# A change to a kernel

A Trainium2 kernel in Tile for eight cores. Each change is traced through the code before it is run; then its result is given, and at the end why.

## The inputs

From the reference program:

~~~python
D_MODEL = 1024
BATCH = 1
SEQ = 256
DEPTH = 1
HEAD_DIM = 64
MOBA_HEADS = D_MODEL // 128
MOBA_WIDTH = MOBA_HEADS * HEAD_DIM
DIFF_HEADS = D_MODEL // 256
DIFF_QK_WIDTH = DIFF_HEADS * 2 * HEAD_DIM
DIFF_VDIM = 2 * HEAD_DIM
DIFF_WIDTH = DIFF_HEADS * DIFF_VDIM
MIX_WIDTH = MOBA_WIDTH + DIFF_WIDTH
IN_WIDTH = 4 * MOBA_WIDTH + 2 * DIFF_QK_WIDTH + 2 * DIFF_WIDTH
MOBA_BLOCK = 256
MOBA_TOPK = 3
MOBA_QCHUNK = 32
DIFF_QBLOCK = 128
NORM_EPS = 1e-6
NEG_INF = -1e30
kernel_name = "hymba_moba_diffattn_alibi_block"
_drawn_inputs = setup_float32
def setup_float32(seed: int = 0) -> dict:
    key = jax.random.key(0)
    ks = jax.random.split(key, 13)
    f32 = jnp.float32
    nrm = lambda k, shape: jax.random.normal(k, shape, dtype=f32)
    return {
        "x": nrm(ks[0], (BATCH, SEQ, D_MODEL)),
        "norm_g": 1.0 + 0.02 * nrm(ks[1], (DEPTH, D_MODEL)),
        "w_in": nrm(ks[2], (DEPTH, D_MODEL, IN_WIDTH)) * D_MODEL ** -0.5,
        "moba_q_norm": 1.0 + 0.02 * nrm(ks[3], (DEPTH, HEAD_DIM)),
        "moba_k_norm": 1.0 + 0.02 * nrm(ks[4], (DEPTH, HEAD_DIM)),
        "diff_q_norm": 1.0 + 0.02 * nrm(ks[5], (DEPTH, HEAD_DIM)),
        "diff_k_norm": 1.0 + 0.02 * nrm(ks[6], (DEPTH, HEAD_DIM)),
        "lambda_q1": 0.1 * nrm(ks[7], (DEPTH, HEAD_DIM)),
        "lambda_k1": 0.1 * nrm(ks[8], (DEPTH, HEAD_DIM)),
        "lambda_q2": 0.1 * nrm(ks[9], (DEPTH, HEAD_DIM)),
        "lambda_k2": 0.1 * nrm(ks[10], (DEPTH, HEAD_DIM)),
        "diff_subln": 1.0 + 0.02 * nrm(ks[11], (DEPTH, DIFF_VDIM)),
        "w_out": nrm(ks[12], (DEPTH, MIX_WIDTH, D_MODEL)) * MIX_WIDTH ** -0.5,
    }
def setup_float32(seed=0):
    import zlib
    import numpy as np
    out = dict(_drawn_inputs(seed))
    spreads = {}
    factors = {'norm_g': 4.009,
     'moba_q_norm': 8.0,
     'moba_k_norm': 8.0,
     'diff_q_norm': 8.0,
     'diff_k_norm': 8.0,
     'lambda_q1': 25.992,
     'lambda_k1': 40.624,
     'lambda_q2': 21.78,
     'lambda_k2': 32.977,
     'diff_subln': 24.467}
    for name, (base, spread) in spreads.items():
        noise = np.random.default_rng([zlib.crc32(name.encode()), seed]).standard_normal(out[name].shape)
        drawn = base * np.exp(spread * noise) if base else spread * noise
        out[name] = __import__('jax').numpy.asarray(drawn.astype(out[name].dtype))
    for name, factor in factors.items():
        out[name] = (out[name] * factor).astype(out[name].dtype)
    return out
def setup_inputs():
    return {k: jnp.asarray(v).astype(jnp.bfloat16) for k, v in setup_float32(0).items()}
~~~

## The kernel

This version passes the check below.

~~~python
import ml_dtypes
import numpy as np
import concourse.bass as bass
from concourse import mybir
BF = mybir.dt.bfloat16
F16 = mybir.dt.float16
F32 = mybir.dt.float32
F32R = mybir.dt.float32r
ALU = mybir.AluOpType
ACT = mybir.ActivationFunctionType
AX = mybir.AxisListType
ET = mybir.EngineType
GROUPS = [list(range(8))]
EPS = 1e-6
LAMBDA_INIT = 0.2
NEG = -1e30
WS = 16.0
def input_shard_spec():
    return {
        "w_in": (None, None, "core_a"),
        "w_out": (None, None, ("core_a", "core_b", "hbm")),
    }
def _core_table():
    rows = np.zeros((8, 128, 8), np.float32)
    for i in range(8):
        f, j = divmod(i, 4)
        if f == 0:
            s0, s1 = 2.0 ** -(2 * j + 1), 2.0 ** -(2 * j + 2)
        else:
            s0 = s1 = 2.0 ** (-2.0 * (j + 1))
        rows[i, :, 0] = f
        rows[i, :, 1] = 1 - f
        rows[i, :, 2] = s0
        rows[i, :, 3] = s1
        rows[i, :, 4] = f / 128.0
        rows[i, :, 5] = f * EPS + (1 - f)
        rows[i, :, 6] = (1 - f) * (1.0 + LAMBDA_INIT)
    return rows
def _ones_table():
    return np.repeat(np.repeat(_core_table()[:, :1, 4:5], 128, 1), 128, 2).astype(ml_dtypes.bfloat16)
def kernel(tc, ins, outs):
    nc = tc.nc
    table = nc.inline_tensor(_core_table(), name="core_table")
    ones_t = nc.inline_tensor(_ones_table(), name="ones_table")
    with (
        tc.sbuf_pool(name="sb", bufs=1) as sb,
        tc.psum_pool(name="ps", bufs=1) as ps,
        tc.manual_schedule(engines={ET.PE, ET.Activation, ET.DVE, ET.SP, ET.Pool}),
    ):
        _body(tc, nc, ins, outs, table, ones_t, sb, ps)
def _body(tc, nc, ins, outs, table, ones_t, sb, ps):
    x, w_in, w_out, out = ins["x"], ins["w_in"], ins["w_out"], outs[0]
    V, S, P, T = nc.vector, nc.scalar, nc.gpsimd, nc.tensor
    S.preload_act_table_set("natural_log_exp_and_others")
    x_sb = sb.tile([128, 2, 1024], BF, name="x_sb")
    for t in range(2):
        nc.sync.dma_start(out=x_sb[:, t, :], in_=x[0, t * 128:(t + 1) * 128, :])
    g8 = sb.tile([128, 8], BF, name="g8")
    nc.sync.dma_start(out=g8[:], in_=ins["norm_g"][0].rearrange("(p c) -> p c", c=8))
    lamv = sb.tile([128, 4, 64], BF, name="lamv")
    pid_a = S.partition_id()
    j_a = S.snap(pid_a % 4)
    pid_s = nc.sync.partition_id()
    j_s = nc.sync.snap(pid_s % 4)
    wv = w_in[0].rearrange("(p c) (s j e) -> p c s j e", c=8, s=4, j=4)
    wqk = sb.tile([128, 2, 8, 128], BF, name="wqk")
    wvg = sb.tile([128, 2, 8, 128], BF, name="wvg")
    def load_w(eng, j, s, dst, a=0, b=8):
        eng.dma_start(out=dst[:, a:b, :], in_=wv[:, a:b, s, bass.ds(j, 1), :].rearrange("p c o e -> p c (o e)"))
    for a in (0, 4):
        load_w(S, j_a, 1, wqk[:, 1, :, :], a, a + 4)
    for a in (0, 4):
        load_w(nc.sync, j_s, 0, wqk[:, 0, :, :], a, a + 4)
    ct = sb.tile([128, 8], F32, name="ct")
    nc.sync.dma_start(out=ct[:], in_=table[bass.ds(pid_s, 1), :, :].rearrange("o p k -> (o p) k"))
    for r, nm_ in enumerate(("lambda_q1", "lambda_k1", "lambda_q2", "lambda_k2")):
        nc.sync.dma_start(out=lamv[:, r, :], in_=ins[nm_][:, :].to_broadcast([128, 64]))
    for sl, d in ((3, 1), (2, 0)):
        for a in (0, 4):
            load_w(nc.sync, j_s, sl, wvg[:, d, :, :], a, a + 4)
    wo = sb.tile([128, 8, 128], BF, name="wo")
    ones = sb.tile([128, 128], BF, name="ones")
    nc.sync.dma_start(out=ones[:], in_=ones_t[bass.ds(pid_s, 1), :, :].rearrange("o p k -> (o p) k"))
    for a, b in ((0, 3), (3, 6), (6, 8)):
        nc.sync.dma_start(out=wo[:, a:b, :], in_=w_out[0, a * 128:b * 128, :].rearrange("(r p) e -> p r e", p=128))
    zero = sb.tile([128, 128], BF, name="zero")
    V.memset(zero[:], 0.0)
    rows = sb.tile([128, 128], BF, name="rows")
    V.memset(rows[:], 0.0)
    zwide = sb.tile([128, 512], BF, name="zwide")
    P.memset(zwide[:], 0.0)
    blk = sb.tile([128, 128], BF, name="blk")
    V.memset(blk[:], 0.0)
    V.memset(blk[0:64, 0:64], 1.0)
    V.memset(blk[64:128, 64:128], 1.0)
    one1 = sb.tile([128, 128], BF, name="one1")
    V.memset(one1[:], 1.0)
    pid_v = V.partition_id()
    o32 = sb.tile([128, 128], BF, name="o32")
    V.memset(o32[:], 1.0 / 32.0)
    ident = sb.tile([128, 128], F16, name="ident")
    P.memset(ident[:], 1.0)
    P.affine_select(out=ident[:], in_=ident[:], pattern=[[-1, 128]], compare_op=ALU.is_equal, fill=0.0, base=0, channel_multiplier=1)
    identb = sb.tile([128, 128], BF, name="identb")
    V.tensor_copy(identb[:], ident[:])
    for r, nm_ in enumerate(("moba_q_norm", "moba_k_norm", "diff_q_norm", "diff_k_norm")):
        P.dma_start(out=rows[r:r + 1, :].rearrange("o (h d) -> o h d", h=2), in_=ins[nm_][:, :].unsqueeze(1).to_broadcast([1, 2, 64]))
    P.dma_start(out=rows[4:5, :], in_=ins["diff_subln"][:, :])
    dist = sb.tile([128, 256], BF, name="dist")
    P.iota(dist[:], pattern=[[1, 256]], base=-128, channel_multiplier=-1, allow_small_or_imprecise_dtypes=True)
    P.affine_select(out=dist[:, 128:256], in_=dist[:, 128:256], pattern=[[-1, 128]], compare_op=ALU.is_ge, fill=NEG, base=0, channel_multiplier=1)
    slope = sb.tile([128, 2, 128], F16, name="slope")
    lj = sb.tile([128, 2, 64], F32, name="lj")
    ld = sb.tile([128, 2], F32, name="ld")
    le = sb.tile([128, 2], F32, name="le")
    lv = lamv[:].rearrange("p (h o) d -> p h o d", o=2)
    warm_ps = ps.tile([128, 128], F32, name="warm_ps", tag="E")
    def warm(n):
        for _ in range(n):
            T.matmul(warm_ps[:], zero[:], zero[:], start=True, stop=True)
    warm(22)
    sp = sb.tile([128, 2, 2], F32, name="sp")
    ms = sb.tile([128, 2], F32, name="ms")
    junk = sb.tile([128, 2, 1024], BF, name="junk")
    rstd = sb.tile([128, 2], F32, name="rstd")
    epsd = sb.tile([128, 2, 128], BF, name="epsd")
    xT = sb.tile([128, 8, 256], BF, name="xT")
    xg = sb.tile([128, 8, 256], BF, name="xg")
    xa_ps = [ps.tile([128, 4, 128], BF, name=f"xa_ps{t}", tag=f"A{t}") for t in range(2)]
    xb_ps = [ps.tile([128, 4, 128], BF, name=f"xb_ps{t}", tag=f"B{t}") for t in range(2)]
    g8f = sb.tile([128, 8], F32, name="g8f")
    g8w = sb.tile([128, 8], F32, name="g8w")
    wqkg = sb.tile([128, 2, 8, 128], F16, name="wqkg")
    TS = (slice(0, 128), slice(128, 256))
    CUT = (512, 560)
    def sumsq_act(t):
        S.activation(junk[:, t, 0:CUT[t]], x_sb[:, t, 0:CUT[t]], ACT.Square, scale=1.0 / 32.0, accum_out=sp[:, t, 0:1])
    def sumsq_dve(t):
        V.scalar_tensor_tensor(out=junk[:, t, CUT[t]:1024], in0=x_sb[:, t, CUT[t]:1024], scalar=1.0 / 1024.0, in1=x_sb[:, t, CUT[t]:1024],
                               op0=ALU.mult, op1=ALU.mult, accum_out=sp[:, t, 1:2])
    def x_transpose(t):
        xv = x_sb[:, t, :].rearrange("p (d c) -> p c d", c=8)
        for c in range(8):
            T.transpose((xa_ps if c < 4 else xb_ps)[t][:, c % 4, :], xv[:, c, :], identb[:])
    def w_act(s, c):
        S.activation(wqkg[:, s, c, :], wqk[:, s, c, :], ACT.Copy, scale=g8w[:, c:c + 1])
    def w_dve(s, c):
        V.tensor_scalar(out=wqkg[:, s, c, :], in0=wqk[:, s, c, :], scalar1=g8w[:, c:c + 1], scalar2=None, op0=ALU.mult)
    def w_pool(s, c):
        P.tensor_scalar(out=wqkg[:, s, c, :], in0=wqk[:, s, c, :], scalar1=g8w[:, c:c + 1], scalar2=1.0, op0=ALU.mult, op1=ALU.mult)
    def xg_act(c):
        S.activation(xg[:, c, :], xT[:, c, :], ACT.Copy, scale=g8f[:, c:c + 1])
    def xg_dve(c):
        V.tensor_scalar(out=xg[:, c, :], in0=xT[:, c, :], scalar1=g8f[:, c:c + 1], scalar2=None, op0=ALU.mult)
    def xg_pool(c):
        P.tensor_scalar(out=xg[:, c, :], in0=xT[:, c, :], scalar1=g8f[:, c:c + 1], scalar2=1.0, op0=ALU.mult, op1=ALU.mult)
    x_transpose(0)
    x_transpose(1)
    sumsq_act(0)
    sumsq_dve(0)
    V.tensor_scalar(out=g8w[:], in0=g8[:], scalar1=WS, scalar2=None, op0=ALU.mult)
    V.tensor_copy(g8f[:], g8[:])
    S.copy(xT[:, 0:4, TS[0]], xa_ps[0][:])
    V.tensor_copy(xT[:, 4:8, TS[0]], xb_ps[0][:])
    sumsq_act(1)
    sumsq_dve(1)
    S.copy(xT[:, 0:4, TS[1]], xa_ps[1][:])
    V.tensor_copy(xT[:, 4:8, TS[1]], xb_ps[1][:])
    w_pool(1, 0)
    w_pool(1, 1)
    w_dve(1, 2)
    w_dve(1, 3)
    w_pool(1, 4)
    w_act(1, 7)
    xg_act(0)
    w_dve(1, 5)
    V.scalar_tensor_tensor(out=ms[:], in0=sp[:, :, 0], scalar=EPS, in1=sp[:, :, 1], op0=ALU.add, op1=ALU.add)
    w_dve(1, 6)
    xg_pool(2)
    w_pool(0, 0)
    w_act(0, 1)
    for t in range(2):
        V.tensor_scalar(out=epsd[:, t, :], in0=identb[:], scalar1=ms[:, t:t + 1], scalar2=64.0 * EPS * WS * WS, op0=ALU.mult, op1=ALU.mult)
    w_dve(0, 2)
    w_dve(0, 3)
    small_ps = ps.tile([128, 5], F32, name="small_ps", tag="A1")
    k_ps = ps.tile([128, 256], F32, name="k_ps", tag="C")
    q_ps = [ps.tile([128, 128], F32, name=f"q_ps{t}", tag=f"B{t}") for t in range(2)]
    ssk_ps = ps.tile([128, 256], F32, name="ssk_ps", tag="A0")
    ssq_ps = [ps.tile([128, 128], F32, name=f"ssq_ps{t}", tag="DW"[t]) for t in range(2)]
    ssk, ssq = ssk_ps[:], (ssq_ps[0][:], ssq_ps[1][:])
    KORDER = (0, 1, 2, 3, 4, 7, 5, 6)
    QORDER = (2, 3, 1, 0, 6, 5, 7, 4)
    def proj_q(t, a, b):
        for c in QORDER[a:b]:
            T.matmul(q_ps[t][:], wqkg[:, 0, c, :], xT[:, c, TS[t]], start=(c == QORDER[0]), stop=(c == QORDER[-1]))
    def add_eps(dst, src):
        T.matmul(dst, one1[:], src, start=True, stop=False)
    s_ps = [[None, None], [None, None]]
    p_sb = [sb.tile([128, 2, 128 * (t + 1)], F16, name=f"p_sb{t}") for t in range(2)]
    def score_bias(t, c):
        s_ps[t][c] = ps.tile([128, 128 * (t + 1)], F32, name=f"s_ps{t}{c}", tag=("A1", "D", "W", "A0")[2 * t + c])
        T.matmul(s_ps[t][c][:], slope[:, c, :], dist[:, 128 - t * 128:256], start=True, stop=False)
    def score(t, c):
        kn = 128 * (t + 1)
        T.matmul(s_ps[t][c][:], qT[c * 64:(c + 1) * 64, TS[t]], kT[c * 64:(c + 1) * 64, 0:kn], start=False, stop=True)
    XORDER = (2, 0, 1, 7, 3, 4, 6, 5)
    def proj_v(t, a=0, b=8):
        for c in XORDER[a:b]:
            T.matmul(v_ps[t][:], xg[:, c, TS[t]], wvg[:, 0, c, :], start=(c == XORDER[0]), stop=(c == XORDER[-1]))
    cols = sb.tile([128, 5], F32, name="cols")
    gains = sb.tile([128, 4], F32, name="gains")
    gqk = sb.tile([128, 1], F32, name="gqk")
    hgain = sb.tile([128, 1], F32, name="hgain")
    sq = sb.tile([128, 2, 256], BF, name="sq")
    rs = sb.tile([128, 2, 256], F32, name="rs")
    kT = sb.tile([128, 256], F16, name="kT")
    qT = sb.tile([128, 256], F16, name="qT")
    nlam = sb.tile([128, 1], F32, name="nlam")
    inv = sb.tile([128, 1], F32, name="inv")
    al = sb.tile([128, 2], F32, name="al")
    oeps = sb.tile([128, 1], F32, name="oeps")
    identa = sb.tile([128, 2, 128], F16, name="identa")
    for c in KORDER:
        T.matmul(k_ps[:], wqkg[:, 1, c, :], xT[:, c, :], start=(c == KORDER[0]), stop=(c == KORDER[-1]))
    S.activation(sq[:, 1, :], k_ps[:], ACT.Square)
    add_eps(ssk, epsd[:])
    for t in range(2):
        add_eps(ssq[t], epsd[:, t, :])
    proj_q(0, 0, 4)
    proj_q(1, 0, 4)
    T.matmul(ssk, blk[:], sq[:, 1, :], start=False, stop=True)
    w_pool(0, 4)
    w_act(0, 5)
    S.activation(rstd[:], ms[:], ACT.Ln)
    S.activation(rstd[:], rstd[:], ACT.Exp, scale=-0.5)
    w_dve(0, 6)
    w_dve(0, 7)
    proj_q(0, 4, 8)
    T.matmul(small_ps[:, 0:5], rows[:], ident[:, 0:5], start=True, stop=True)
    proj_q(1, 4, 8)
    xr = sb.tile([128, 2, 128], BF, name="xr")
    xg_dve(1)
    V.scalar_tensor_tensor(out=lj[:], in0=lv[:, :, 0, :], scalar=ct[:, 0:1], in1=lv[:, :, 1, :], op0=ALU.mult, op1=ALU.mult)
    V.reduce_sum(ld[:], lj[:], axis=AX.X)
    V.tensor_copy(cols[:], small_ps[:, 0:5])
    xg_dve(7)
    V.scalar_tensor_tensor(out=gains[:, 0:1], in0=cols[:, 0:1], scalar=ct[:, 1:2], in1=cols[:, 1:2], op0=ALU.mult, op1=ALU.mult)
    V.scalar_tensor_tensor(out=gains[:, 1:2], in0=cols[:, 2:3], scalar=ct[:, 0:1], in1=cols[:, 3:4], op0=ALU.mult, op1=ALU.mult)
    for c in range(2):
        P.tensor_scalar(out=slope[:, c, :], in0=ident[:], scalar1=ct[:, 2 + c:3 + c], scalar2=1.0, op0=ALU.mult, op1=ALU.mult)
    rd = sb.tile([128, 2, 128], F16, name="rd")
    rb_ps = ps.tile([128, 256], F32, name="rb_ps", tag="E")
    rb = sb.tile([128, 256], F32, name="rb")
    for t in range(2):
        P.tensor_scalar(out=rd[:, t, :], in0=identb[:], scalar1=rstd[:, t:t + 1], scalar2=32.0, op0=ALU.mult, op1=ALU.mult)
    for c in (3, 4, 6):
        xg_pool(c)
    def ln_q(t):
        T.matmul(ssq[t], blk[:], sq[:, 0, TS[t]], start=False, stop=True)
        S.activation(rs[:, 0, TS[t]], ssq[t], ACT.Ln)
    def exp_q(t):
        S.activation(rs[:, 0, TS[t]], rs[:, 0, TS[t]], ACT.Exp, scale=-0.5)
    S.activation(rs[:, 1, :], ssk, ACT.Ln, scale=1.0 / 64.0)
    S.activation(sq[:, 0, TS[0]], q_ps[0][:], ACT.Square)
    S.activation(le[:], ld[:], ACT.Exp)
    S.activation(sq[:, 0, TS[1]], q_ps[1][:], ACT.Square)
    V.tensor_tensor(out=gqk[:], in0=gains[:, 0:1], in1=gains[:, 1:2], op=ALU.add)
    V.tensor_scalar(out=nlam[:], in0=le[:, 1:2], scalar1=le[:, 0:1], scalar2=-LAMBDA_INIT, op0=ALU.subtract, op1=ALU.add)
    V.tensor_scalar(out=inv[:], in0=nlam[:], scalar1=-1.0, scalar2=1.0, op0=ALU.mult, op1=ALU.max)
    S.activation(rs[:, 1, :], rs[:, 1, :], ACT.Exp, scale=-0.5)
    ln_q(0)
    ln_q(1)
    for t in range(2):
        exp_q(t)
    score_bias(0, 0)
    score_bias(1, 1)
    score_bias(0, 1)
    score_bias(1, 0)
    T.matmul(rb_ps[:], o32[:], rd[:], start=True, stop=True)
    V.scalar_tensor_tensor(out=kT[:], in0=k_ps[:], scalar=gqk[:, 0:1], in1=rs[:, 1, :], op0=ALU.mult, op1=ALU.mult)
    V.tensor_tensor(out=inv[:], in0=inv[:], in1=nlam[:], op=ALU.max)
    V.tensor_tensor(out=qT[:, TS[0]], in0=q_ps[0][:], in1=rs[:, 0, TS[0]], op=ALU.mult)
    V.tensor_tensor(out=qT[:, TS[1]], in0=q_ps[1][:], in1=rs[:, 0, TS[1]], op=ALU.mult)
    V.reciprocal(al[:, 0:1], inv[:])
    S.copy(rb[:], rb_ps[:])
    xg_act(5)
    v_ps = [ps.tile([128, 128], F32, name=f"v_ps{t}", tag=("E", "B1")[t]) for t in range(2)]
    for t, c in ((0, 0), (0, 1), (1, 0), (1, 1)):
        score(t, c)
    vs = sb.tile([128, 2, 258], BF, name="vs")
    vs_own = vs[:].rearrange("p t (h x) -> p t h x", x=129)[:, :, :, 0:128:2]
    vs_other = vs[:, :, 1:255].rearrange("p t (h x) -> p t h x", x=127)[:, :, :, 0:127:2]
    def v_own(t):
        src = v_ps[t][:].rearrange("p (h e) -> p h e", h=2)
        if t == 0:
            S.activation(vs_own[:, t], src, ACT.Copy, scale=rstd[:, t:t + 1])
        else:
            V.tensor_scalar(out=vs_own[:, t], in0=src, scalar1=rstd[:, t:t + 1], scalar2=None, op0=ALU.mult)
    def v_other(t):
        P.tensor_scalar(out=vs_other[:, t], in0=vs_own[:, t], scalar1=ct[:, 0:1], scalar2=1.0, op0=ALU.mult, op1=ALU.mult)
    nm = sb.tile([128, 2, 2], F32, name="nm")
    rsum = sb.tile([128, 2, 2], F32, name="rsum")
    dg = sb.tile([128, 2, 2, 128], F16, name="dg")
    def row_max(t, c):
        V.tensor_reduce(out=nm[:, t, c:c + 1], in_=s_ps[t][c][:], axis=AX.X, op=ALU.max, negate=True)
    def exp(t, c):
        S.activation(p_sb[t][:, c, :], s_ps[t][c][:], ACT.Exp, bias=nm[:, t, c:c + 1], accum_out=rsum[:, t, c:c + 1])
    def recip(t, c):
        V.reciprocal(rsum[:, t, c:c + 1], rsum[:, t, c:c + 1])
    def diagonal(t, c):
        if t == 0:
            P.tensor_scalar(out=dg[:, t, c, :], in0=identa[:, c, :], scalar1=rsum[:, t, c:c + 1], scalar2=1.0, op0=ALU.mult, op1=ALU.mult)
        else:
            V.tensor_scalar(out=dg[:, t, c, :], in0=identa[:, c, :], scalar1=rsum[:, t, c:c + 1], scalar2=None, op0=ALU.mult)
    pT0_ps = ps.tile([128, 2, 128], F32, name="pT0_ps", tag="B0")
    pT1_ps = [ps.tile([128, 2, 128], F32, name=f"pT1_ps{c}", tag=("D", "A1")[c]) for c in range(2)]
    pT = [sb.tile([128, 2, t + 1, 128], F16, name=f"pT{t}") for t in range(2)]
    def p_transpose(t, c):
        for kb in range(t + 1):
            dst = pT0_ps[:, c, :] if t == 0 else pT1_ps[c][:, kb, :]
            T.matmul(dst, p_sb[t][:, c, kb * 128:(kb + 1) * 128], dg[:, t, c, :], start=True, stop=True)
    g_ps = ps.tile([128, 256], F32, name="g_ps", tag="C")
    gn = sb.tile([128, 256], F32, name="gn")
    gm = sb.tile([128, 256], F32, name="gm")
    gs = sb.tile([128, 256], F32, name="gs")
    gh = sb.tile([128, 256], F32, name="gh")
    def proj_g(t):
        for c in range(8):
            T.matmul(g_ps[:, TS[t]], wvg[:, 1, c, :], xg[:, c, TS[t]], start=(c == 0), stop=(c == 7))
    row_max(0, 0)
    exp(0, 0)
    V.scalar_tensor_tensor(out=al[:, 1:2], in0=nlam[:], scalar=al[:, 0:1], in1=ct[:, 6:7], op0=ALU.mult, op1=ALU.add)
    for c in range(2):
        P.tensor_scalar(out=identa[:, c, :], in0=ident[:], scalar1=al[:, c:c + 1], scalar2=1.0, op0=ALU.mult, op1=ALU.mult)
    row_max(0, 1)
    exp(0, 1)
    row_max(1, 0)
    exp(1, 0)
    recip(0, 0)
    row_max(1, 1)
    exp(1, 1)
    recip(0, 1)
    proj_g(0)
    proj_g(1)
    P.tensor_scalar(out=gains[:, 2:3], in0=cols[:, 4:5], scalar1=ct[:, 0:1], scalar2=(1.0 - LAMBDA_INIT), op0=ALU.mult, op1=ALU.mult)
    P.tensor_tensor(out=oeps[:], in0=al[:, 0:1], in1=al[:, 0:1], op=ALU.mult)
    P.tensor_tensor(out=hgain[:], in0=gains[:, 2:3], in1=ct[:, 1:2], op=ALU.add)
    P.tensor_tensor(out=oeps[:], in0=oeps[:], in1=ct[:, 5:6], op=ALU.mult)
    diagonal(0, 0)
    diagonal(0, 1)
    V.tensor_tensor(out=gn[:], in0=g_ps[:], in1=rb[:], op=ALU.mult)
    recip(1, 0)
    V.tensor_scalar(out=gm[:], in0=gn[:], scalar1=-40.0, scalar2=None, op0=ALU.max)
    recip(1, 1)
    diagonal(1, 0)
    proj_v(0)
    v_own(0)
    v_other(0)
    S.activation(gm[:], gm[:], ACT.Exp, scale=-1.0)
    proj_v(1)
    p_transpose(0, 0)
    p_transpose(0, 1)
    S.copy(pT[0][:, :, 0, :], pT0_ps[:])
    diagonal(1, 1)
    v_own(1)
    v_other(1)
    P.tensor_scalar(out=gh[:], in0=gn[:], scalar1=hgain[:, 0:1], scalar2=1.0, op0=ALU.mult, op1=ALU.mult)
    p_transpose(1, 0)
    p_transpose(1, 1)
    S.activation(gm[:], gm[:], ACT.Ln, bias=1.0)
    V.tensor_copy(pT[1][:, 0, :, :], pT1_ps[0][:])
    V.tensor_copy(pT[1][:, 1, :, :], pT1_ps[1][:])
    V.tensor_copy(xr[:], x_sb[:, :, bass.ds(pid_v * 128, 128)])
    HALVES = (slice(0, 64), slice(64, 128))
    PIECES = [(t, r) for t in range(2) for r in HALVES]
    every = [sb.tile([128, 8, 64], BF, name=f"every{i}") for i in range(4)]
    yall = [sb.tile([128, 8, 128], BF, name=f"yall{t}") for t in range(2)]
    got = {}
    osq = sb.tile([128, 2, 128], BF, name="osq")
    og = sb.tile([128, 2, 128], F32, name="og")
    ors = sb.tile([128, 2, 128], F32, name="ors")
    mixT = [sb.tile([128, 64], BF, name=f"mixT{i}") for i in range(4)]
    y = [sb.tile([128, 128], BF, name=f"y{i}") for i in range(4)]
    oa_ps = [ps.tile([128, 128], F32, name=f"oa_ps{t}", tag=("A0", "B0")[t]) for t in range(2)]
    ov_ps = [ps.tile([128, 128], F32, name=f"ov_ps{t}", tag=("W", "E")[t]) for t in range(2)]
    os_ps = [ps.tile([128, 128], F32, name=f"os_ps{t}", tag=("C", "B1")[t]) for t in range(2)]
    y_ps = [ps.tile([128, 128], F32, name=f"y_ps{i}", tag=("D", "A1", "A0", "C")[i]) for i in range(4)]
    def values(t):
        n = 2 * (t + 1)
        for dst in (oa_ps[t], ov_ps[t]):
            for i in range(n):
                c, kb = i // (t + 1), i % (t + 1)
                T.matmul(dst[:], vs[:, kb, c:256:2], pT[t][:, c, kb, :], start=(i == 0), stop=(i == n - 1))
        S.activation(osq[:, t, :], oa_ps[t][:], ACT.Square)
    def sub_ln(t):
        S.activation(ors[:, t, :], os_ps[t][:], ACT.Ln, bias=oeps[:, 0:1])
    def sub_exp(t):
        S.activation(ors[:, t, :], ors[:, t, :], ACT.Exp, scale=-0.5)
    def gated(t):
        V.tensor_tensor(out=og[:, t, :], in0=ov_ps[t][:], in1=gs[:, TS[t]], op=ALU.mult)
    def mix(t):
        for i in (2 * t, 2 * t + 1):
            r = PIECES[i][1]
            V.tensor_tensor(out=mixT[i][:], in0=og[:, t, r], in1=ors[:, t, r], op=ALU.mult)
            got[i] = cc.remote_dma_broadcast_einops(every[i][:], mixT[i][:], remote_sem=cc.sems[i], repeat="R p f -> S p R f")
    with tc.collective(replica_groups=GROUPS, shared_outs=[b[:] for b in every + yall], sems=8) as cc:
        values(0)
        S.activation(gm[:], gm[:], ACT.Exp, scale=-1.0)
        for t in range(2):
            V.tensor_tensor(out=gs[:, TS[t]], in0=gh[:, TS[t]], in1=gm[:, TS[t]], op=ALU.mult)
        T.matmul(os_ps[0][:], ones[:], osq[:, 0, :], start=True, stop=True)
        sub_ln(0)
        values(1)
        sub_exp(0)
        T.matmul(os_ps[1][:], ones[:], osq[:, 1, :], start=True, stop=True)
        gated(0)
        mix(0)
        gated(1)
        sub_ln(1)
        sub_exp(1)
        mix(1)
        for i, (t, r) in enumerate(PIECES):
            T.matmul(y_ps[i][r, :], ident[:, r], xr[:, t, :], start=True, stop=False)
        warm_ps = ps.tile([128, 512], F32, name="warm2_ps", tag="B0")
        for _ in range(4):
            T.matmul(warm_ps[:], zero[:], zwide[:], start=True, stop=True)
        for i, (t, r) in enumerate(PIECES):
            cc.wait_inc(cc.sems[i], got[i], acquire=[every[i][:]])
            for k in range(8):
                T.matmul(y_ps[i][r, :], every[i][:, k, :], wo[:, k, :], start=False, stop=(k == 7))
            S.copy(y[i][r, :], y_ps[i][r, :])
            got[4 + i] = cc.remote_dma_broadcast_einops(yall[t][r], y[i][r, :], remote_sem=cc.sems[4 + i], repeat="R p f -> S p R f")
        for i, (t, r) in enumerate(PIECES):
            cc.wait_inc(cc.sems[4 + i], got[4 + i], acquire=[yall[t][r]])
    for t in range(2):
        for r in (slice(0, 48), slice(48, 128)):
            nc.sync.dma_start(out=out[0, t * 128 + r.start:t * 128 + r.stop, :], in_=yall[t][r].rearrange("p r e -> p (r e)"))
~~~

## The check

Each version is built for the chip and then run in the instruction-level simulator with its race detector on. The run must end, and the outputs must be finite and agree with the reference within bounds. A version can fail by a data race, a semaphore race, a deadlock, NaN or inf, wrong values, a read of memory that it has not written, or a refusal by the build. The simulator fills memory that was never written with NaN and refuses most reads of bytes that still belong to an earlier tile. Tile gives a tile its slot at its first write; tiles of one tag take their slots in the order in which the code first writes them, while other ready work may be reordered; a deadlock over slots is found when the kernel is built.

## Change 1, to the kernel above

~~~diff
--- before.py
+++ after.py
@@ -21,7 +21,7 @@
         "w_out": (None, None, ("core_a", "core_b", "hbm")),
     }
 def _core_table():
-    rows = np.zeros((8, 128, 8), np.float32)
+    rows = np.zeros((8, 128, 9), np.float32)
     for i in range(8):
         f, j = divmod(i, 4)
         if f == 0:
@@ -35,6 +35,8 @@
         rows[i, :, 4] = f / 128.0
         rows[i, :, 5] = f * EPS + (1 - f)
         rows[i, :, 6] = (1 - f) * (1.0 + LAMBDA_INIT)
+        rows[i, 0:4, 7] = (1 - f, f, 0, 0)
+        rows[i, 0:4, 8] = (0, 0, f * (1.0 - LAMBDA_INIT), 1 - f)
     return rows
 def _ones_table():
     return np.repeat(np.repeat(_core_table()[:, :1, 4:5], 128, 1), 128, 2).astype(ml_dtypes.bfloat16)
@@ -71,7 +73,7 @@
         load_w(S, j_a, 1, wqk[:, 1, :, :], a, a + 4)
     for a in (0, 4):
         load_w(nc.sync, j_s, 0, wqk[:, 0, :, :], a, a + 4)
-    ct = sb.tile([128, 8], F32, name="ct")
+    ct = sb.tile([128, 9], F32, name="ct")
     nc.sync.dma_start(out=ct[:], in_=table[bass.ds(pid_s, 1), :, :].rearrange("o p k -> (o p) k"))
     for r, nm_ in enumerate(("lambda_q1", "lambda_k1", "lambda_q2", "lambda_k2")):
         nc.sync.dma_start(out=lamv[:, r, :], in_=ins[nm_][:, :].to_broadcast([128, 64]))
@@ -85,8 +87,9 @@
         nc.sync.dma_start(out=wo[:, a:b, :], in_=w_out[0, a * 128:b * 128, :].rearrange("(r p) e -> p r e", p=128))
     zero = sb.tile([128, 128], BF, name="zero")
     V.memset(zero[:], 0.0)
-    rows = sb.tile([128, 128], BF, name="rows")
-    V.memset(rows[:], 0.0)
+    rows = sb.tile([4, 2, 128], BF, name="rows")
+    V.memset(rows[:], 1.0)
+    rprod = sb.tile([4, 128], F32, name="rprod")
     zwide = sb.tile([128, 512], BF, name="zwide")
     P.memset(zwide[:], 0.0)
     blk = sb.tile([128, 128], BF, name="blk")
@@ -103,9 +106,9 @@
     P.affine_select(out=ident[:], in_=ident[:], pattern=[[-1, 128]], compare_op=ALU.is_equal, fill=0.0, base=0, channel_multiplier=1)
     identb = sb.tile([128, 128], BF, name="identb")
     V.tensor_copy(identb[:], ident[:])
-    for r, nm_ in enumerate(("moba_q_norm", "moba_k_norm", "diff_q_norm", "diff_k_norm")):
-        P.dma_start(out=rows[r:r + 1, :].rearrange("o (h d) -> o h d", h=2), in_=ins[nm_][:, :].unsqueeze(1).to_broadcast([1, 2, 64]))
-    P.dma_start(out=rows[4:5, :], in_=ins["diff_subln"][:, :])
+    for r, k, nm_ in ((0, 0, "moba_q_norm"), (0, 1, "moba_k_norm"), (1, 0, "diff_q_norm"), (1, 1, "diff_k_norm")):
+        P.dma_start(out=rows[r:r + 1, k, :].rearrange("o (h d) -> o h d", h=2), in_=ins[nm_][:, :].unsqueeze(1).to_broadcast([1, 2, 64]))
+    P.dma_start(out=rows[2:3, 0, :], in_=ins["diff_subln"][:, :])
     dist = sb.tile([128, 256], BF, name="dist")
     P.iota(dist[:], pattern=[[1, 256]], base=-128, channel_multiplier=-1, allow_small_or_imprecise_dtypes=True)
     P.affine_select(out=dist[:, 128:256], in_=dist[:, 128:256], pattern=[[-1, 128]], compare_op=ALU.is_ge, fill=NEG, base=0, channel_multiplier=1)
@@ -183,7 +186,7 @@
         V.tensor_scalar(out=epsd[:, t, :], in0=identb[:], scalar1=ms[:, t:t + 1], scalar2=64.0 * EPS * WS * WS, op0=ALU.mult, op1=ALU.mult)
     w_dve(0, 2)
     w_dve(0, 3)
-    small_ps = ps.tile([128, 5], F32, name="small_ps", tag="A1")
+    small_ps = ps.tile([128, 2], F32, name="small_ps", tag="A1")
     k_ps = ps.tile([128, 256], F32, name="k_ps", tag="C")
     q_ps = [ps.tile([128, 128], F32, name=f"q_ps{t}", tag=f"B{t}") for t in range(2)]
     ssk_ps = ps.tile([128, 256], F32, name="ssk_ps", tag="A0")
@@ -208,10 +211,7 @@
     def proj_v(t, a=0, b=8):
         for c in XORDER[a:b]:
             T.matmul(v_ps[t][:], xg[:, c, TS[t]], wvg[:, 0, c, :], start=(c == XORDER[0]), stop=(c == XORDER[-1]))
-    cols = sb.tile([128, 5], F32, name="cols")
-    gains = sb.tile([128, 4], F32, name="gains")
-    gqk = sb.tile([128, 1], F32, name="gqk")
-    hgain = sb.tile([128, 1], F32, name="hgain")
+    cols = sb.tile([128, 2], F32, name="cols")
     sq = sb.tile([128, 2, 256], BF, name="sq")
     rs = sb.tile([128, 2, 256], F32, name="rs")
     kT = sb.tile([128, 256], F16, name="kT")
@@ -237,16 +237,15 @@
     w_dve(0, 6)
     w_dve(0, 7)
     proj_q(0, 4, 8)
-    T.matmul(small_ps[:, 0:5], rows[:], ident[:, 0:5], start=True, stop=True)
     proj_q(1, 4, 8)
+    T.matmul(small_ps[:], rprod[:], ct[0:4, 7:9], start=True, stop=True)
     xr = sb.tile([128, 2, 128], BF, name="xr")
-    xg_dve(1)
+    V.tensor_tensor(out=rprod[:], in0=rows[:, 0, :], in1=rows[:, 1, :], op=ALU.mult)
     V.scalar_tensor_tensor(out=lj[:], in0=lv[:, :, 0, :], scalar=ct[:, 0:1], in1=lv[:, :, 1, :], op0=ALU.mult, op1=ALU.mult)
     V.reduce_sum(ld[:], lj[:], axis=AX.X)
-    V.tensor_copy(cols[:], small_ps[:, 0:5])
+    xg_dve(1)
+    V.tensor_copy(cols[:], small_ps[:])
     xg_dve(7)
-    V.scalar_tensor_tensor(out=gains[:, 0:1], in0=cols[:, 0:1], scalar=ct[:, 1:2], in1=cols[:, 1:2], op0=ALU.mult, op1=ALU.mult)
-    V.scalar_tensor_tensor(out=gains[:, 1:2], in0=cols[:, 2:3], scalar=ct[:, 0:1], in1=cols[:, 3:4], op0=ALU.mult, op1=ALU.mult)
     for c in range(2):
         P.tensor_scalar(out=slope[:, c, :], in0=ident[:], scalar1=ct[:, 2 + c:3 + c], scalar2=1.0, op0=ALU.mult, op1=ALU.mult)
     rd = sb.tile([128, 2, 128], F16, name="rd")
@@ -265,9 +264,9 @@
     S.activation(sq[:, 0, TS[0]], q_ps[0][:], ACT.Square)
     S.activation(le[:], ld[:], ACT.Exp)
     S.activation(sq[:, 0, TS[1]], q_ps[1][:], ACT.Square)
-    V.tensor_tensor(out=gqk[:], in0=gains[:, 0:1], in1=gains[:, 1:2], op=ALU.add)
     V.tensor_scalar(out=nlam[:], in0=le[:, 1:2], scalar1=le[:, 0:1], scalar2=-LAMBDA_INIT, op0=ALU.subtract, op1=ALU.add)
     V.tensor_scalar(out=inv[:], in0=nlam[:], scalar1=-1.0, scalar2=1.0, op0=ALU.mult, op1=ALU.max)
+    V.tensor_tensor(out=inv[:], in0=inv[:], in1=nlam[:], op=ALU.max)
     S.activation(rs[:, 1, :], rs[:, 1, :], ACT.Exp, scale=-0.5)
     ln_q(0)
     ln_q(1)
@@ -278,11 +277,11 @@
     score_bias(0, 1)
     score_bias(1, 0)
     T.matmul(rb_ps[:], o32[:], rd[:], start=True, stop=True)
-    V.scalar_tensor_tensor(out=kT[:], in0=k_ps[:], scalar=gqk[:, 0:1], in1=rs[:, 1, :], op0=ALU.mult, op1=ALU.mult)
-    V.tensor_tensor(out=inv[:], in0=inv[:], in1=nlam[:], op=ALU.max)
+    V.scalar_tensor_tensor(out=kT[:], in0=k_ps[:], scalar=cols[:, 0:1], in1=rs[:, 1, :], op0=ALU.mult, op1=ALU.mult)
+    V.reciprocal(al[:, 0:1], inv[:])
     V.tensor_tensor(out=qT[:, TS[0]], in0=q_ps[0][:], in1=rs[:, 0, TS[0]], op=ALU.mult)
     V.tensor_tensor(out=qT[:, TS[1]], in0=q_ps[1][:], in1=rs[:, 0, TS[1]], op=ALU.mult)
-    V.reciprocal(al[:, 0:1], inv[:])
+    V.scalar_tensor_tensor(out=al[:, 1:2], in0=nlam[:], scalar=al[:, 0:1], in1=ct[:, 6:7], op0=ALU.mult, op1=ALU.add)
     S.copy(rb[:], rb_ps[:])
     xg_act(5)
     v_ps = [ps.tile([128, 128], F32, name=f"v_ps{t}", tag=("E", "B1")[t]) for t in range(2)]
@@ -330,7 +329,6 @@
             T.matmul(g_ps[:, TS[t]], wvg[:, 1, c, :], xg[:, c, TS[t]], start=(c == 0), stop=(c == 7))
     row_max(0, 0)
     exp(0, 0)
-    V.scalar_tensor_tensor(out=al[:, 1:2], in0=nlam[:], scalar=al[:, 0:1], in1=ct[:, 6:7], op0=ALU.mult, op1=ALU.add)
     for c in range(2):
         P.tensor_scalar(out=identa[:, c, :], in0=ident[:], scalar1=al[:, c:c + 1], scalar2=1.0, op0=ALU.mult, op1=ALU.mult)
     row_max(0, 1)
@@ -343,9 +341,7 @@
     recip(0, 1)
     proj_g(0)
     proj_g(1)
-    P.tensor_scalar(out=gains[:, 2:3], in0=cols[:, 4:5], scalar1=ct[:, 0:1], scalar2=(1.0 - LAMBDA_INIT), op0=ALU.mult, op1=ALU.mult)
     P.tensor_tensor(out=oeps[:], in0=al[:, 0:1], in1=al[:, 0:1], op=ALU.mult)
-    P.tensor_tensor(out=hgain[:], in0=gains[:, 2:3], in1=ct[:, 1:2], op=ALU.add)
     P.tensor_tensor(out=oeps[:], in0=oeps[:], in1=ct[:, 5:6], op=ALU.mult)
     diagonal(0, 0)
     diagonal(0, 1)
@@ -365,7 +361,7 @@
     diagonal(1, 1)
     v_own(1)
     v_other(1)
-    P.tensor_scalar(out=gh[:], in0=gn[:], scalar1=hgain[:, 0:1], scalar2=1.0, op0=ALU.mult, op1=ALU.mult)
+    P.tensor_scalar(out=gh[:], in0=gn[:], scalar1=cols[:, 1:2], scalar2=1.0, op0=ALU.mult, op1=ALU.mult)
     p_transpose(1, 0)
     p_transpose(1, 1)
     S.activation(gm[:], gm[:], ACT.Ln, bias=1.0)
~~~

### Trace

1. The diff, hunk by hunk.
 - `_core_table` widens to 9 columns; columns 7 and 8 are filled on partitions 0 to 3.
 - `ct` becomes [128, 9].
 - `rows` becomes [4, 2, 128] filled with 1.0; a new F32 tile `rprod` [4, 128] appears.
 - The five gain DMAs are re-aimed at rows 0 to 2.
 - `small_ps` shrinks to [128, 2], tag A1.
 - `cols` becomes [128, 2]; `gains`, `gqk`, `hgain` go.
 - The small matmul moves behind `proj_q(1, 4, 8)` and takes `rprod` and `ct[0:4, 7:9]`; a DVE multiply writes `rprod`; `xg_dve(1)` moves down; two gain ops go.
 - The `gqk` add goes; the `inv` max moves up.
 - `kT` takes `cols[:, 0:1]`; the reciprocal into `al[:, 0:1]` and the write of `al[:, 1:2]` move up.
 - The old write of `al[:, 1:2]` and the two Pool gain ops go.
 - `gh` takes `cols[:, 1:2]`.

2. Table. Does `rows[i, 0:4, 7] = (1 - f, f, 0, 0)` fit? The target has four entries and the tuple four. Core 0 (f=0) gives (1,0,0,0) and (0,0,0,1); core 3 is the same; core 7 (f=1) gives (0,1,0,0) and (0,0,0.8,0). `_ones_table` reads only column 4. `ct` is loaded as [128, 9] from [1, 128, 9], so the shapes agree.

3. Gain rows. Do all bytes of `rows` have a writer? `V.memset(rows[:], 1.0)` covers 4 partitions by 256 elements. DMAs then overwrite (0,0), (0,1), (1,0), (1,1) and (2,0). Left at 1.0 are (2,1), (3,0) and (3,1). The memset is traced before the DMAs and overlaps them, so the DMAs wait for it. The product rows would be moba q·k, diff q·k, subln·1 and 1·1.

4. Algebra of the replacement. With K=4, output column 0 is (1-f)·moba q·k + f·diff q·k, which is the old `gqk`. Column 1 is f·0.8·subln + (1-f), which is the old `hgain`: `gains[:, 2:3]` was subln·f·0.8, then (1-f) was added. The values would agree if `rprod` held the product.

5. Operand legality. `rprod` is [4, 128] F32 as stationary and `ct[0:4, 7:9]` is [4, 2] F32 as moving; both start at partition 0, and the output is 128 partitions by 2 fp32 columns, 8 bytes of one bank. `V.tensor_tensor` takes two BF inputs from SBUF in the same quadrant and writes F32 to SBUF. Nothing illegal shows there.

6. Who writes `rprod` before its first read? The lines in order are:
 `proj_q(1, 4, 8)`
 `T.matmul(small_ps[:], rprod[:], ct[0:4, 7:9], start=True, stop=True)`
 `xr = sb.tile(...)`
 `V.tensor_tensor(out=rprod[:], in0=rows[:, 0, :], in1=rows[:, 1, :], op=ALU.mult)`
 The only earlier mention of `rprod` is `sb.tile([4, 128], F32, name="rprod")`, which writes nothing. No memset or DMA touches it.

7. Could Tile still order the multiply ahead of the matmul, since they sit on different engines? Dependencies come from the access history as each instruction is traced. At the matmul that history holds no writer of `rprod`, so no read-after-write edge exists. The multiply, traced later, is a write after a read: it is made to wait for the matmul, the reverse of what is needed. The old matmul read `rows`, written by the memset and DMAs far above, so it had no such inversion. The emission is straight line, each line once, so no earlier trip supplies the bytes.

8. What is in `rprod` at the read? The tile gets its slot at its first write, which is that later multiply. The matmul therefore reads a tile without written contents, and without a slot at that point of the trace. Even if an address were fixed, the bytes were never written and the simulator holds NaN there. Every one of the 4 by 128 entries is affected, on all eight cores. No schedule repairs it.

9. Downstream, were the read let through: NaN weights make `small_ps` NaN, `cols` copies it, `kT` multiplies by `cols[:, 0:1]`, and the scores follow. That is a consequence, not the first event.

10. Tag A1. Order of first writes: `xa_ps[1]` by the transposes, `small_ps` by the matmul, then `s_ps[0][0]` by `score_bias(0, 0)`, then `pT1_ps[1]`, then `y_ps[1]`. `small_ps` is last read by `V.tensor_copy(cols[:], small_ps[:])`, traced before `score_bias(0, 0)`; that copy needs only the matmul. No slot cycle forms here.

11. The lambda chain. `nlam`, then `inv` = max(-nlam, 1), then max with nlam, then `al[:, 0:1]` = 1/inv, then `al[:, 1:2]`: each is on DVE and traced after its input. The Pool ops for `identa` and `oeps` follow both `al` writes. The moves keep every writer ahead of its reader.

12. `xg_dve(1)` now follows `reduce_sum`; its readers `proj_g` and `proj_v` come much later. `gh` reads `cols[:, 1:2]` on Pool from SBUF, after the copy out of PSUM. No use of `gqk`, `gains` or `hgain` remains in the listed lines.

13. Weighing. Table, algebra, operands, tags and the moved lambda ops all close. One fault remains and is certain on every schedule: the small matmul reads `rprod` ahead of its only write. It should be met at that read, as access to never-written memory; NaN spreading would be the later form, and a builder complaint is a smaller possibility. The forecast is a failure by an unwritten read.

Verdict before the run: it reads memory that it has not written, or goes out of bounds (chance of passing: 4 in 100).

### Result

The version read memory that it had not written, or went out of bounds.

~~~text
concourse.bass_interp.WorkerFailure: Worker process crashed during simulation: 1 (exit code 1), 2 (exit code 1), 3 (exit code 1), 4 (exit code 1), 5 (exit code 1), 6 (exit code 1), 7 (exit code 1), 8 (exit code 1)
Worker 1 raised RuntimeError: Attempt to read data for sbuf tensor rprod_139 (id: 16) accessed memory that's uninitialized
(The other workers' errors are in this exception's `raised`, and on stderr.)
~~~

## Trying a fix

Steps 6 to 8 found this fault: worker 1's uninitialized read of sbuf tensor rprod_139 is the small matmul's read of `rprod`, traced ahead of the only `V.tensor_tensor` that writes it. The multiply must precede that matmul, so that the read waits for written bytes.

~~~diff
--- before.py
+++ after.py
@@ -239,7 +239,7 @@
     proj_q(0, 4, 8)
     proj_q(1, 4, 8)
+    V.tensor_tensor(out=rprod[:], in0=rows[:, 0, :], in1=rows[:, 1, :], op=ALU.mult)
     T.matmul(small_ps[:], rprod[:], ct[0:4, 7:9], start=True, stop=True)
     xr = sb.tile([128, 2, 128], BF, name="xr")
-    V.tensor_tensor(out=rprod[:], in0=rows[:, 0, :], in1=rows[:, 1, :], op=ALU.mult)
     V.scalar_tensor_tensor(out=lj[:], in0=lv[:, :, 0, :], scalar=ct[:, 0:1], in1=lv[:, :, 1, :], op0=ALU.mult, op1=ALU.mult)
     V.reduce_sum(ld[:], lj[:], axis=AX.X)
~~~

The multiply now fills all 4 by 128 entries of `rprod` before the matmul is traced, and the matmul waits for it. The multiply needs only the memset and gain DMAs of `rows` as data, and no DVE line above it waits for the small matmul or a later PE line, so the new wait of PE on DVE closes no cycle. No tile or byte is added. The remaining risk is a second fault hidden so far, in the four-partition fp32 matmul or the re-aimed DMAs; the gain algebra agrees with the old one, so a pass is likely. Chance of passing: 91 in 100.

The patched version passed the check.

The run confirms that the patched version passes the whole check, the fp32 matmul on four partitions and the re-aimed gain DMAs included; it was not run on a chip. The patch cures the fault, for PE now waits on a real product. It gives up no part of the change and adds only the wait that the data needs. The multiply could equally stand higher, anywhere below the DMAs into `rows`.

## Why change 1 failed

The deciding rule is that Tile makes a read wait only for writes already traced. It comes from Tile's tracking of accesses in code order. Before the change the small matmul read `rows`, whose memset and DMAs stand far above it, so the read always had writers to wait for. A chip would be harmed too (not run): the matmul would take stale SBUF bytes as weights, which reach `kT` and `gh` through `cols`.

The trace in hindsight. The forecast was right. Step 6 decided it by listing the lines in order, and steps 7 and 8 added the reversed dependency and the unwritten bytes. The result settles which form comes first: the read itself is refused, so neither the NaN spread of step 9 nor the builder complaint that step 13 left open was met. Recounted and holding: nine table columns, the 4 by 128 product, five DMAs into five of the eight 128-element entries of `rows` with the other three left at 1.0, and the column values for f=0 and f=1. The pass of the patched version agrees with what steps 4, 5, 10 and 11 concluded.

To carry over. When a change adds a computed tile, or moves the line that writes one or the line that reads it, check that the producer's line stands above the first read, whether or not the two run on one engine, because Tile makes a read wait only for writes already traced.
